# Hybrid block stack: gated mixers, delta rule, retention, feed-forward, 256 tokens

A Trainium2 kernel in Tile, and a series of changes to it. Each change is traced through the code, then its result is given.

The residual stays in SBUF as `st.x`, and weights are streamed by `nc.sync` DMA in chunks that are split into a high and a low float32r part, so that each product is three matmuls accumulated in PSUM. Vector and scalar instructions evacuate each PSUM tile, scale it and write the next operand. A `Mixer` runs its steps in `MIX_ORDER` over views of a few large scratch tiles, while short-lived work goes through pools whose tiles share slots by tag, such as `w2`. In `hg_scores` the decayed score matrix `S` is built level by level: `cum` is referenced to the end of each left half, exponentiated, multiplied by `k` or `q`, and the matmul results are copied into the part of `S` that the level owns. Semaphores are generated from the recorded reads and writes, and a slot passes on once every access to its tile is done.

## The inputs

The reference program's inputs, by name, type and shape:

~~~text
x: float32 [1, 256, 1024]
norm_ffn1: float32 [2, 1024]
ffn1_gate: float32 [2, 1024, 2816]
ffn1_up: float32 [2, 1024, 2816]
ffn1_down: float32 [2, 2816, 1024]
norm_mix: float32 [2, 1024]
w_in: float32 [2, 1024, 3592]
hg_lb: float32 [2, 256]
hg_norm_w: float32 [2, 64]
gd_conv_w: float32 [2, 4, 1536]
gd_a_log: float32 [2, 4]
gd_dt_bias: float32 [2, 4]
gd_norm_w: float32 [2, 128]
rg_conv_w: float32 [2, 4, 256]
rg_conv_b: float32 [2, 256]
rg_wr: float32 [2, 4, 64, 64]
rg_br: float32 [2, 256]
rg_wi: float32 [2, 4, 64, 64]
rg_bi: float32 [2, 256]
rg_lambda: float32 [2, 256]
w_out: float32 [2, 1024, 1024]
norm_ffn2: float32 [2, 1024]
ffn2_gate: float32 [2, 1024, 2816]
ffn2_up: float32 [2, 1024, 2816]
ffn2_down: float32 [2, 2816, 1024]
norm_final: float32 [1024]
p_2: float32 [1, 1, 256, 256]
positions_2: int32 [1, 256]
w_in_2: float32 [1, 1024, 12800]
b_gate_2: float32 [1, 2, 1024]
w_ret_out_2: float32 [1, 2048, 1024]
w_dil_out_2: float32 [1, 512, 1024]
w_o_2: float32 [1, 1024, 1024]
g_pre_mix_2: float32 [1, 1024]
g_post_mix_2: float32 [1, 1024]
g_pre_mlp_2: float32 [1, 1024]
g_post_mlp_2: float32 [1, 1024]
w_up_2: float32 [1, 1024, 4096]
w_down_2: float32 [1, 4096, 1024]
g_pre_ple_2: float32 [1, 1024]
w_ple_gate_2: float32 [1, 1024, 1024]
b_ple_gate_2: float32 [1, 1024]
w_ple_in_2: float32 [1, 256, 1024]
g_post_ple_2: float32 [1, 1024]
~~~

## The kernel

This version passes the check below. Parts that the changes do not touch are left out, as marked.

~~~python
from contextlib import ExitStack
import numpy as np
import concourse.bass as bass
import concourse.tile as tile
from concourse import mybir
F32 = mybir.dt.float32
F32R = mybir.dt.float32r
I32 = mybir.dt.int32
AF = mybir.ActivationFunctionType
ALU = mybir.AluOpType
AX = mybir.AxisListType
P = 128
S = 256
D = 1024
EPS = 1e-6
KC = 2
RS0, RS1, RS2 = 1.876217511, -1.251283910, 0.375067548
class Weights:
    def __init__(self, dram, size):
        self.dram, self.size, self.parts, self.off = dram, size, [], 0
    def of(self, array):
        return Weight(self, array)
    def host(self):
        assert self.off == self.size
        return np.concatenate(self.parts)
class Weight:
    def __init__(self, all_, array):
        self.all, self.array = all_, array
    def chunk(self, k0, nkt, c0, n):
        a = self.all
        part = self.array[k0:k0 + nkt * P, c0:c0 + n].reshape(nkt, P, n).transpose(1, 0, 2)
        a.parts.append(part.reshape(-1))
        o, a.off = a.off, a.off + part.size
        return a.dram[o:a.off].rearrange("(p k c) -> p k c", p=P, k=nkt)
class Ctx:
    def __init__(self, tc, stack):
        self.tc = tc
        self.nc = tc.nc
        pool = lambda name, bufs, **k: stack.enter_context(tc.tile_pool(name=name, bufs=bufs, **k))
# ... lines 40 to 54 left out
        self.ones = self.const.tile([P, P], F32, name="ones")
        nc.vector.memset(self.ones, 1.0)
        self.ident = self.const.tile([P, P], F32, name="ident")
        nc.gpsimd.affine_select(self.ident, self.ones, pattern=[[-1, P]], compare_op=ALU.is_equal,
                                fill=0.0, base=0, channel_multiplier=1)
    def nm(self, s):
        self.n += 1
        return f"{s}_{self.n}"
    def wchunk(self, w, k0, nkt, c0, n, room=None):
        nc = self.nc
        raw = self.raw.tile([P, KC, 512], F32, tag="raw", name=self.nm("raw"))[:, :nkt, :n]
        nc.sync.dma_start(raw, w.chunk(k0, nkt, c0, n))
        if room is None:
            room = tuple(self.wsp.tile([P, KC, 512], F32R, tag=i, name=self.nm(i)) for i in ("wh", "wl"))
        h, l = (a[:, :nkt, :n] for a in room)
        nc.scalar.copy(h, raw)
        nc.vector.tensor_tensor(l, raw, h.bitcast(F32), op=ALU.subtract)
        return h, l
    def mm_tile(self, name="mm"):
        return self.ps_mm.tile([P, 512], F32, tag="mm", name=self.nm(name))
    def x_tile(self, name="x", tag=None):
        if tag is None:
            self.nx += 1
            tag = self.xtags[self.nx % len(self.xtags)]
        return self.ps_x.tile([P, 512], F32, tag=tag, name=self.nm(name))
    def w2(self, name="w"):
        return self.w2p.tile([P, 520], F32, tag="w2", name=self.nm(name))[:, :512]
    def hT_tile(self, j, dtype=None):
        return tuple(self.keep.tile([P, 8, S], F32R, tag=f"hT{i}{j}", name=self.nm("hT")) for i in "hl")
    def scratch(self, which):
        return self.keep.tile([P, 2048], F32, tag=f"hT{which}", name=self.nm("scr"))
    def big(self, name="b"):
        return self.m4.tile([P, 1040], F32, tag="m4", name=self.nm(name))
    def gemm_tok(self, xs, w, kt0, nkt, c0, n, outs=None, first=True, last=True, wk0=0):
        nc = self.nc
        xs = xs if isinstance(xs, list) else [xs]
        if outs is None:
            outs = [self.mm_tile() for _ in range(2)]
        for g in range(0, nkt, KC):
            m = min(KC, nkt - g)
            wh, wl = self.wchunk(w, (wk0 + g) * P, m, c0, n)
            for t in range(2):
                self.mm_tok(outs[t][:, :n], xs, kt0 + g, m, t, wh, wl, first and g == 0, last and g + m == nkt)
        return outs
    def mm_tok(self, o, xs, kt0, m, t, wh, wl, a, z):
        nc = self.nc
        tok = slice(t * P, (t + 1) * P)
        for k in range(m):
            xh, xl = xs[(kt0 + k) // 8]
            kt = (kt0 + k) % 8
            nc.tensor.matmul(o, xh[:, kt, tok], wh[:, k], start=a and k == 0, stop=False)
            nc.tensor.matmul(o, xh[:, kt, tok], wl[:, k], start=False, stop=False)
            nc.tensor.matmul(o, xl[:, kt, tok], wh[:, k], start=False, stop=z and k == m - 1)
# ... lines 108 to 146 left out
    def split(self, h, l, src, scale=None):
        nc = self.nc
        if scale is None:
            nc.scalar.copy(h, src)
            nc.vector.tensor_tensor(l, src, h.bitcast(F32), op=ALU.subtract)
        else:
            nc.scalar.activation(h, src, AF.Copy, scale=scale)
            nc.vector.scalar_tensor_tensor(l, src, scale, h.bitcast(F32), op0=ALU.mult, op1=ALU.subtract)
    def rsqrt(self, out, x, shape, mul=None):
        nc = self.nc
        tl = lambda n: self.small.tile(shape, F32, tag=f"{n}{shape}", name=self.nm(n))
        one = shape == [P, 1]
        y, w, a = tl("rsy"), tl("rsw"), tl("rsa")
        nc.vector.tensor_scalar(y.bitcast(I32), x.bitcast(I32), -0.5, float(0x5f375a86), op0=ALU.mult, op1=ALU.add)
        if one:
            nc.vector.scalar_tensor_tensor(w, y, y, x, op0=ALU.mult, op1=ALU.mult)
# ... lines 163 to 177 left out
class Stream:
    def __init__(self, c, x_dram):
        self.c = c
        nc = c.nc
        self.x = c.keep.tile([P, 2, D], F32, tag="x", name="x_res")
        for t in range(2):
            nc.sync.dma_start(self.x[:, t], x_dram[t * P:(t + 1) * P, :])
    def norm_T(self, wT, extra=None, by_tok=False):
        c, nc = self.c, self.c.nc
        h = c.keep.tile([P, 8, S], F32R, tag="xTh", name=c.nm("xTh"))
        l = c.keep.tile([P, 8, S], F32R, tag="xTl", name=c.nm("xTl"))
        ss = c.small.tile([P, 2, 2], F32, tag="ss", name=c.nm("ss"))
        def squares(half, t):
            nc.scalar.activation(c.w2("junk"), self.x[:, t, half * 512:(half + 1) * 512], AF.Square,
                                 accum_out=ss[:, t, half:half + 1])
            if extra is not None:
                extra(half, t)
        if by_tok:
            for t in range(2):
                tok = slice(t * P, (t + 1) * P)
                for half in range(2):
                    ps = c.x_tile("xtr").rearrange("p (a b) -> p a b", a=4)
# ... lines 200 to 220 left out
        m = c.small.tile([P, 2], F32, tag="m", name=c.nm("m"))
        r = c.small.tile([P, 2], F32, tag="r", name=c.nm("r"))
# ... lines 223 to 226 left out
def hidden_T(c, hT, hc, t, f0, n):
    nc = c.nc
    ps = c.x_tile("htr").rearrange("p (a b) -> p a b", a=4)
    nb = n // P
    for b in range(nb):
        nc.tensor.transpose(ps[:, b], hc[:, b * P:(b + 1) * P], c.ident)
    k0 = f0 // P
    h, l = hT[k0 // 8]
    k0 %= 8
    c.split(h[:, k0:k0 + nb, t * P:(t + 1) * P], l[:, k0:k0 + nb, t * P:(t + 1) * P], ps[:, :nb])
def hidden_split(c, hT, hc, f0, nb):
    k0 = f0 // P
    h, l = hT[k0 // 8]
    k0 %= 8
    c.split(h[:, k0:k0 + nb], l[:, k0:k0 + nb], hc)
def ffn(c, st, wT, wg, wu, wd, F):
# ... lines 243 to 245 left out
    rq = c.small.tile([P, 2], F32, tag="rr", name=c.nm("rr"))
    nc.vector.tensor_scalar(rq, r, 0.25, None, op0=ALU.mult)
    KF = F // P
    hT = [c.hT_tile(j) for j in range((KF + 7) // 8)]
    rb = bc(rbc.unsqueeze(1), [P, 2, S])
    for c0 in range(0, F, 512):
        n = min(512, F - c0)
        g = c.gemm_feat(xs, wg, 8, c0, n)
        gs = []
        for i in range(n // 256):
            gn, th = v2(c.w2("gn"), 2), v2(c.w2("th"), 2)
            nc.vector.tensor_tensor(gn, v2(g[i], 2), rb, op=ALU.mult)
            nc.scalar.activation(th, gn, AF.Tanh, scale=0.5)
            nc.vector.scalar_tensor_tensor(th, th, 1.0, gn, op0=ALU.add, op1=ALU.mult)
            gs.append(th)
        u = c.gemm_feat(xs, wu, 8, c0, n)
        for i in range(n // 256):
            nc.vector.tensor_tensor(gs[i], gs[i], v2(u[i], 2), op=ALU.mult)
            hidden_split(c, hT, gs[i], c0 + 256 * i, 2)
    for c0 in (0, 512):
        o = c.gemm_tok(hT, wd, 0, KF, c0, 512)
        for t in range(2):
            xx = st.x[:, t, c0:c0 + 512]
            nc.vector.scalar_tensor_tensor(xx, o[t], rq[:, t:t + 1], xx, op0=ALU.mult, op1=ALU.add)
CTAB = 1804
LEVELS = (64, 32, 16, 8, 4)
def consts_np():
    i = np.arange(P)
    t, s = i[:, None], i[None, :]
    out = {}
    out["triu"] = (t <= s) * 1.0
    out["sufs"] = (t > s) * 1.0
    out["negm"] = np.where(t > s, -1e30, 0.0)
    own = lambda a: np.stack([a[r, 32 * (r // 32):32 * (r // 32) + 32] for r in range(P)])
    for b in (16, 8, 4, 2, 1):
        m = (t // (2 * b) == s // (2 * b)) & ((t // b) % 2 == 1) & ((s // b) % 2 == 0)
        odd = np.nonzero((i // b) % 2)[0]
        if b in LEVELS:
            out[f"mc{b}"] = m[odd].T * 1.0
        if b > 1:
            out[f"m{b}"] = m * 1.0
        else:
            out["mto1"] = own(m.T * 1.0)
    out["g4"] = ((t // 4 == s // 4) & (t >= s)).T * 1.0
    out["io"] = own(np.eye(P))
    out["q4"] = (i[:, None] // 32 == np.arange(4)) * 1.0
    out["q2"] = (i[:, None] // 32 % 2 == np.arange(2)) * 1.0
    layout, o = {}, 0
    for n, a in out.items():
        layout[n] = (o, a.shape[1])
        o += a.shape[1]
    return np.ascontiguousarray(np.concatenate(list(out.values()), 1).astype(np.float32)), layout
CONST_TAB, CONST_LAYOUT = consts_np()
def bc(ap, shape):
    return ap.broadcast_to(list(shape))
def log1p_small(c, out, e, shape):
    nc = c.nc
    z = c.small.tile(shape, F32, tag=f"lz{shape}", name=c.nm("lz"))
    z2 = c.small.tile(shape, F32, tag=f"lz2{shape}", name=c.nm("lz2"))
    a = c.small.tile(shape, F32, tag=f"la{shape}", name=c.nm("la"))
# ... lines 306 to 314 left out
def softplus(c, out, x, shape):
    nc = c.nc
    e = c.small.tile(shape, F32, tag=f"spe{shape}", name=c.nm("spe"))
    l = c.small.tile(shape, F32, tag=f"spl{shape}", name=c.nm("spl"))
    nc.vector.scalar_tensor_tensor(e, x, -1.0, x, op0=ALU.mult, op1=ALU.max)
    nc.scalar.activation(e, e, AF.Exp, scale=-1.0)
    log1p_small(c, l, e, shape)
    nc.vector.scalar_tensor_tensor(out, x, 0.0, l, op0=ALU.max, op1=ALU.add)
def load_cols(c, col, layout):
    t = c.const.tile([P, col.shape[1]], F32, name="colp")
    c.nc.scalar.dma_start(t, col)
    return {k: t[:, o:o + w] for k, (o, w) in layout.items()}
class MixParams:
    def __init__(self, c, cols, rows, rg_blocks):
# ... lines 329 to 331 left out
        self.row = c.const.tile([P, 2, 2, 4], F32, name="hrows")
        for i, nme in enumerate(("gd_dt_bias", "gd_a_log")):
            nc.sync.dma_start(self.row[:, i], rows[nme].partition_broadcast(P))
        self.nea = c.const.tile([P, 2, 4], F32, name="nea")
        nc.scalar.activation(self.nea, self.row[:, 1], AF.Exp)
        nc.vector.tensor_scalar(self.nea, self.nea, -1.0, None, op0=ALU.mult)
        self.bd = c.const.tile([P, 2, 2, 2, P], F32, name="bd")
        nc.gpsimd.memset(self.bd, 0.0)
        for L in range(2):
            for gi, nme in enumerate(("rg_wr", "rg_wi")):
                w = rg_blocks[nme]
                for b in range(2):
                    nc.sync.dma_start(self.bd[b * 64:(b + 1) * 64, L, gi, :, b * 64:(b + 1) * 64],
                                      w[L, b::2].rearrange("j i o -> i j o"))
        lam = c.const.tile([P, 4], F32, name="nlam")
        self.sp = c.const.tile([P, 4], F32, name="spl")
# ... lines 348 to 350 left out
        self.hb = c.const.tile([P, 8], F32, name="hb")
# ... lines 352 to 354 left out
        e = c.const.tile([P, 4], F32, name="lbe")
        m = c.const.tile([P, 2], F32, name="lbm")
        self.lb = c.const.tile([P, 2], F32, name="lb")
        self.lbc = c.const.tile([P, 2], F32, name="lbc")
# ... lines 359 to 369 left out
def load_consts(c, tab):
    t = c.keep.tile([P, CTAB], F32, tag="ctab", name="ctab")[:, :CONST_TAB.shape[1]]
    c.nc.sync.dma_start(t, tab)
    c.K = {n: t[:, o:o + w] for n, (o, w) in CONST_LAYOUT.items()}
    c.K["ident"] = c.ident
    c.seg = c.const.tile([P, 4, P], F32, name="seg")
    c.nc.vector.memset(c.seg, 1.0)
    c.nc.vector.memset(c.seg[:, :, 0:1], 0.0)
def r_broadcast(c, r):
    nc = c.nc
    ps = c.x_tile("rbc")
    for t in range(2):
        dg = c.small.tile([P, P], F32, tag="dg", name=c.nm("dg"))
        nc.vector.tensor_scalar(dg, c.ident, r[:, t:t + 1], None, op0=ALU.mult)
        nc.tensor.matmul(ps[:, t * P:(t + 1) * P], c.ones, dg, start=True, stop=True)
    o = c.small.tile([P, S], F32, tag="rbcs", name=c.nm("rbcs"))
    nc.scalar.copy(o, ps[:, :S])
    return o
def v2(ap, a):
    return ap.rearrange("p (a b) -> p a b", a=a)
MIX_ORDER = "rg ba k gates dk solve0 hg vg hgs v solve1 hgo both dv1 q dv0 dq z core0 core1 dout out".split()
class Mixer:
    def __init__(self, c, st, prm, w_in, w_out, L):
# ... lines 393 to 396 left out
        self.rh = c.small.tile([P, 2], F32, tag="rh", name=c.nm("rh"))
        c.nc.vector.tensor_scalar(self.rh, self.r, 0.5, None, op0=ALU.mult)
        self.r16 = c.small.tile([P, 2], F32, tag="r16", name=c.nm("r16"))
        c.nc.vector.tensor_scalar(self.r16, self.r, 1.0 / 16, None, op0=ALU.mult)
        self.y = c.hT_tile(0)
        sc = [c.scratch(w).rearrange("p (n h t) -> p n h t", h=4, t=P) for w in ("h1", "l1", "h2", "l2")]
        self.LT = [sc[0][:, i] for i in range(3)]
        self.AT = [sc[0][:, 3], sc[1][:, 0], sc[1][:, 1]]
        self.TT = [sc[1][:, 2], sc[1][:, 3]]
        self.T = [sc[2][:, 0], sc[2][:, 1]]
        self.V = sc[2][:, 2:4]
        self.E = [sc[3][:, i] for i in range(3)]
        rp = [c.rowp.tile([P, D], F32, tag="rowp", name=c.nm("hS")) for _ in range(2)]
        self.S = rp[0].rearrange("p (i t) -> p i t", t=P)
        self.Sx = rp[1][:, :512].rearrange("p (i t) -> p i t", t=P)
        self.Tc = [v2(rp[1][:, i:i + P], 4) for i in range(512, 1024, P)]
        s3 = [c.scratch(w) for w in ("h3", "l3")]
        v3 = lambda t, i, a: t[:, i * 512:(i + 1) * 512].rearrange("p (a b) -> p a b", a=a)
        self.q, self.k, self.cum = (v3(s3[0], i, 2) for i in range(3))
        self.hv, self.hgz = v3(s3[0], 3, 2), v3(s3[1], 0, 2)
        self.sz = s3[1][:, 512:1536].rearrange("p (a b) -> p a b", a=2)
        qb = lambda a: a.rearrange("p (i h t) -> p i h t", i=4, h=2)
        self.qbd = [qb(s3[1][:, 1536:2048]), qb(sc[3][:, 3].rearrange("p a b -> p (a b)"))]
        self.Z, self.og, self.gs = [], [], []
        d = {}
        tok = lambda c0, n: c.gemm_tok(self.xs, self.w, 0, 8, c0, n)
        steps = dict(
            ba=self.proj_ba, gates=self.gates,
            k=lambda: d.update(k=self.conv_feat(1536, 4)),
# ... lines 426 to 441 left out
    def project(self, w_out):
        c, st = self.c, self.st
        out = [[c.mm_tile() for _ in range(2)] for _ in range(2)]
        for i, k0 in enumerate((6, 0, 2, 4)):
            for ch in range(2):
                c.gemm_tok(self.y, w_out, k0, 2, ch * 512, 512, outs=out[ch], first=i == 0, last=i == 3, wk0=k0)
        for ch in range(2):
            for t in range(2):
                xx = st.x[:, t, ch * 512:(ch + 1) * 512]
                c.nc.vector.tensor_tensor(xx, out[ch][t], xx, op=ALU.add)
    def gemm(self, c0, n):
        return self.c.gemm_feat(self.xs, self.w, 8, c0, n)
    def proj_ba(self):
        c, nc = self.c, self.nc
        ps = c.gemm_tok(self.xs, self.w, 0, 8, 2820, 260)
        self.ab = c.small.tile([P, 2, 8], F32, tag="ab", name=c.nm("ab"))
        for t in range(2):
            nc.vector.tensor_scalar(self.ab[:, t], ps[t][:, 252:260], self.r[:, t:t + 1], None, op0=ALU.mult)
        self.z_gate(ps, 260, 252)
    def z_gate(self, ps, f0, n):
        c, nc = self.c, self.nc
        for t in range(2):
            th = c.w2("th")[:, :n]
            nc.scalar.activation(th, ps[t][:, :n], AF.Tanh, scale=self.rh[:, t:t + 1])
            nc.vector.scalar_tensor_tensor(self.sz[:, t, f0:f0 + n], th, 1.0, ps[t][:, :n],
                                           op0=ALU.add, op1=ALU.mult)
    def gates(self):
        c, nc, L = self.c, self.nc, self.L
        sh = [P, 2, 4]
        tl = lambda s, n: c.small.tile(s, F32, tag=n, name=c.nm(n))
# ... lines 472 to 481 left out
        self.g = g
        ps = c.x_tile("cum")
        g8 = g.rearrange("p a b -> p (a b)")
        nc.tensor.matmul(ps[:, 0:8], c.K["triu"], g8, start=True, stop=True)
        nc.tensor.matmul(ps[:, 8:12], c.K["sufs"], g[:, 0], start=True, stop=True)
        self.ncum = tl([P, 12], "ncum")
        nc.vector.tensor_scalar(self.ncum[:, 0:8], ps[:, 0:8], -1.0, None, op0=ALU.mult)
        nc.vector.tensor_copy(self.ncum[:, 8:12], ps[:, 8:12])
        for t in range(2):
            ps = v2(c.x_tile("cumrow"), 4)
            for h in range(4):
                nc.tensor.matmul(ps[:, h], bc(g[:, t, h:h + 1], [P, P]), c.K["triu"], start=True, stop=True)
            for h in range(4):
                nc.vector.scalar_tensor_tensor(self.E[t][:, h], ps[:, h], self.ncum[:, 4 * t + h:4 * t + h + 1],
# ... lines 496 to 500 left out
    def conv_feat(self, c0, blk):
        c, nc = self.c, self.nc
        ps = self.gemm(c0, 512)
        o = c.big("cv")[:, :1024].rearrange("p (b t) -> p b t", b=4)
        w = self.prm.col["gd_conv"][:, self.L * 48:(self.L + 1) * 48]
        for i in range(2):
            xp = c.w2p.tile([P, 520], F32, tag="w2", name=c.nm("xp"))[:, :518].rearrange("p (b t) -> p b t", b=2)
            nc.gpsimd.memset(xp[:, :, 0:3], 0.0)
            nc.vector.tensor_tensor(xp[:, :, 3:259], v2(ps[i], 2), bc(self.rbc.unsqueeze(1), [P, 2, S]), op=ALU.mult)
            wc = lambda tap: w[:, (blk + b) * 4 + tap:(blk + b) * 4 + tap + 1]
            for b2 in range(2):
                b = 2 * i + b2
                nc.scalar.activation(o[:, b], xp[:, b2, 0:S], AF.Copy, scale=wc(0))
            for b2 in range(2):
                b = 2 * i + b2
# ... lines 516 to 522 left out
    def lengths(self, src):
        c, nc = self.c, self.nc
        ps = c.x_tile("ssl")
        for b2 in range(2):
            sq = v2(c.w2("sq"), 2)
            nc.scalar.activation(sq, src[:, 2 * b2:2 * b2 + 2], AF.Square)
            for b in range(2):
                for t in range(2):
                    j = t * 4 + b2 * 2 + b
                    nc.tensor.matmul(ps[:, j:j + 1], sq[:, b, t * P:(t + 1) * P], c.ones[:, 0:1], start=True, stop=True)
        return v2(ps[:, :8], 2)
    BLOCKS = ((0, 0), (1, 1), (0, 1))
    def scores(self, k, src, i):
        c, nc = self.c, self.nc
        sb, tb = self.BLOCKS[i]
        ps = v2(c.x_tile("dS"), 4)
        for h in range(4):
            nc.tensor.matmul(ps[:, h], k[:, h, sb * P:(sb + 1) * P], src[:, h, tb * P:(tb + 1) * P], start=True, stop=True)
        return ps
    def delta_k(self, k):
        c, nc = self.c, self.nc
        tl = lambda n: c.small.tile([P, 2, 4], F32, tag=n, name=c.nm(n))
# ... lines 545 to 552 left out
        for i in range(3):
            for h in range(4):
                nc.scalar.activation(self.E[i][:, h], self.E[i][:, h], AF.Copy, scale=cs[:, self.BLOCKS[i][0], h:h + 1])
            nc.vector.tensor_tensor(self.LT[i], self.scores(k, k, i), self.E[i], op=ALU.mult)
    def delta_v(self, v, t):
        c, nc = self.c, self.nc
        ps = v2(c.x_tile("vT"), 4)
        for h in range(4):
            nc.tensor.transpose(ps[:, h], v[:, h, t * P:(t + 1) * P], c.ident)
        for h in range(4):
            nc.scalar.activation(self.V[:, t, h], ps[:, h], AF.Copy, scale=self.vs[:, t, h:h + 1])
    def delta_q(self, q, k):
        c, nc = self.c, self.nc
        self.qe = c.small.tile([P, 2, 4], F32, tag="qe", name=c.nm("qe"))
        nc.vector.tensor_scalar(self.qe, self.lengths(q), 128 * EPS, 512 * EPS * EPS, op0=ALU.mult, op1=ALU.add)
        for i in range(3):
            nc.vector.tensor_tensor(self.AT[i], self.scores(k, q, i), self.E[i], op=ALU.mult)
    def delta_solve(self, t):
        c, nc, K = self.c, self.nc, self.c.K
        h4 = lambda a: bc(a.unsqueeze(1), [P, 4, a.shape[1]])
        mi = lambda n: K[n].bitcast(I32)
        qd = lambda q: slice(32 * q, 32 * q + 32)
        f = lambda a: a.rearrange("p h t -> p (h t)")
        bank = c.x_tile("sv", "xa")
        ps4 = lambda half, w: bank[:, 256 * half:256 * half + 4 * w].rearrange("p (h w) -> p h w", h=4)
        TTc, Tc = self.Tc[2 * t:2 * t + 2]
        T, TT, LT = self.T[t], self.TT[t], self.LT[t]
        def mm4(o, lhsT, rhs):
            for h in range(4):
                nc.tensor.matmul(o[:, h], lhsT[:, h], rhs[:, h], start=True, stop=True)
        def neg(o, i):
            nc.scalar.activation(o, i, AF.Copy, scale=-1.0)
        LTb, LT32 = (c.ret.tile([P, 4, P], F32, tag="rot", name=c.nm("LTm")) for _ in range(2))
        T64, TT64 = (v2(T[:, i:i + 2].rearrange("p a b -> p (a b)"), 4) for i in (0, 2))
        nc.gpsimd.memset(LTb, 0.0)
        nc.gpsimd.memset(LT32, 0.0)
        for q in range(4):
            neg(LTb[qd(q), :, qd(q)], LT[qd(q), :, qd(q)])
        nc.gpsimd.tensor_copy(TTc, h4(K["io"]))
        for q in range(4):
            nc.vector.copy_predicated(TTc[qd(q)], h4(mi("mto1"))[qd(q)], LTb[qd(q), :, qd(q)])
        nc.vector.transpose(f(Tc), f(TTc))
        for q in (0, 2):
            neg(LT32[qd(q), :, qd(q + 1)], LT[qd(q), :, qd(q + 1)])
        for b in (2, 4, 8, 16):
# ... lines 598 to 601 left out
            q4 = lambda a: a.rearrange("p h (q w) -> p h q w", q=4)
            nc.vector.copy_predicated(q4(pm), q4(h4(mi(f"m{b}"))), bc(ps.unsqueeze(2), [P, 4, 4, 32]))
            pq = ps4(1, 32)
            mm4(pq, pm, TTc)
# ... lines 606 to 609 left out
        PF = LTb
        nc.gpsimd.memset(PF, 0.0)
        for q in (1, 3):
            nc.scalar.copy(PF[qd(q), :, qd(q - 1)], ps[qd(q)])
        pq = ps4(1, 32)
        mm4(pq, PF, TTc)
        for q in range(4):
            nc.scalar.activation(TT[:, :, qd(q)], TTc, AF.Copy, scale=K["q4"][:, q:q + 1])
        for q in range(2):
            nc.scalar.activation(T64[:, :, qd(q)], Tc, AF.Copy, scale=K["q2"][:, q:q + 1])
            nc.scalar.activation(TT64[:, :, qd(q)], TTc, AF.Copy, scale=K["q2"][:, q:q + 1])
        for q in (0, 2):
            nc.vector.transpose(T64[qd(q + 1), :, 0:32], pq[qd(q)])
# ... lines 623 to 626 left out
        PF = LT32
        nc.gpsimd.memset(PF, 0.0)
        neg(PF[64:, :, 0:64], ps[64:])
        pq = ps4(1, 64)
        mm4(pq, PF, TT64)
        nc.scalar.copy(TT[0:64, :, 64:], pq[0:64])
    def delta_core(self, t):
        c, nc = self.c, self.nc
        if t == 1:
            ps = v2(c.x_tile("LZ"), 4)
            for h in range(4):
                nc.tensor.matmul(ps[:, h], self.LT[2][:, h], self.Z[0][:, h], start=True, stop=True)
            nc.vector.tensor_tensor(self.V[:, 1], self.V[:, 1], ps, op=ALU.subtract)
        ps = v2(c.x_tile("Zp"), 4)
        for h in range(4):
            nc.tensor.matmul(ps[:, h], self.TT[t][:, h], self.V[:, t, h], start=True, stop=True)
        z = self.T[t]
        nc.scalar.copy(z, ps)
        self.Z.append(z)
        po = v2(c.x_tile("og"), 4)
        for h in range(4):
            if t == 0:
                nc.tensor.matmul(po[:, h], self.AT[0][:, h], self.Z[0][:, h], start=True, stop=True)
            else:
                nc.tensor.matmul(po[:, h], self.AT[2][:, h], self.Z[0][:, h], start=True, stop=False)
                nc.tensor.matmul(po[:, h], self.AT[1][:, h], self.Z[1][:, h], start=False, stop=True)
        o = self.TT[t]
        nc.scalar.copy(o, po)
        self.og.append(o)
        self.gs.append(self.head_scale(o, t, 4, P, self.qe[:, t]))
    def delta_out(self):
        c, nc = self.c, self.nc
        for t in range(2):
            yt, sz = v2(c.w2("yt"), 4), v2(self.sz[:, t], 4)
            nc.vector.tensor_tensor(yt, self.og[t], sz, op=ALU.mult)
            nc.vector.tensor_tensor(yt, yt, bc(self.gs[t].unsqueeze(2), [P, 4, P]), op=ALU.mult)
            self.y_T(yt, t, 2, 4, self.prm.col["gd_norm_w"][:, self.L:self.L + 1])
    def head_scale(self, po, t, H, dv, e):
        c, nc = self.c, self.nc
        tl = lambda n: c.small.tile([P, H], F32, tag=n, name=c.nm(n), bufs=4)
        sq = v2(c.w2("sqo")[:, :H * dv], H)
        nc.scalar.activation(sq, po, AF.Square)
        ms, rs = tl("hms"), tl("hrs")
        nc.vector.tensor_reduce(ms, sq, axis=AX.X, op=ALU.add)
        nc.vector.scalar_tensor_tensor(ms, ms, 1.0 / dv, e, op0=ALU.mult, op1=ALU.add)
        c.rsqrt(rs, ms, [P, H], self.rh[:, t:t + 1])
        return rs
    def y_T(self, yt, t, k0, nb, w):
        c, nc = self.c, self.nc
        ps = v2(c.x_tile("yT"), 4)
        flat = yt.rearrange("p a b -> p (a b)")
        for b in range(nb):
            nc.tensor.transpose(ps[:, b], flat[:, b * P:(b + 1) * P], c.ident)
        tok = slice(t * P, (t + 1) * P)
        c.split(self.y[0][:, k0:k0 + nb, tok], self.y[1][:, k0:k0 + nb, tok], ps[:, :nb], scale=w)
    def hg_prep(self, ps):
        c, nc, L = self.c, self.nc, self.L
        rb = bc(self.rbc.unsqueeze(1), [P, 2, S])
        x = v2(c.w2("hx"), 2)
        e = v2(c.w2("he"), 2)
# ... lines 687 to 707 left out
        f = lambda a: a.rearrange("p a b -> p (a b)")
        nc.vector.tensor_tensor_scan(f(self.cum), f(c.seg), f(lf), 0.0, op0=ALU.mult, op1=ALU.add)
        qx = v2(c.w2("qx"), 2)
        th = v2(c.w2("th"), 2)
        nc.vector.tensor_tensor(qx, v2(ps[0], 2), rb, op=ALU.mult)
        nc.scalar.activation(th, qx, AF.Tanh, scale=0.5)
        nc.vector.scalar_tensor_tensor(self.q, th, 1.0, qx, op0=ALU.add, op1=ALU.mult)
    def hg_vg(self, ps):
        c, nc = self.c, self.nc
        for t in range(2):
            nc.scalar.activation(self.hv[:, t], ps[t][:, :256], AF.Copy, scale=self.r16[:, t:t + 1])
            th = c.w2("th")[:, :256]
            nc.scalar.activation(th, ps[t][:, 256:], AF.Tanh, scale=self.rh[:, t:t + 1])
            nc.vector.scalar_tensor_tensor(self.hgz[:, t], th, 1.0, ps[t][:, 256:], op0=ALU.add, op1=ALU.mult)
    def hg_scores(self):
        c, nc = self.c, self.nc
        q, k, cum = self.q, self.k, self.cum
        S = self.S
        qd = lambda x: slice(32 * x, 32 * x + 32)
        nc.gpsimd.memset(S, 0.0)
        for z in self.qbd:
            nc.gpsimd.memset(z, 0.0)
        A, B = v2(c.w2("hA"), 2), v2(c.w2("hB"), 2)
        nc.gpsimd.tensor_copy(A[:, :, P:], cum[:, :, P:])
        nc.vector.tensor_tensor(A[:, :, :P], bc(cum[:, :, P - 1:P], [P, 2, P]), cum[:, :, :P], op=ALU.subtract)
        nc.scalar.activation(A, A, AF.Exp)
        nc.vector.tensor_tensor(B[:, :, P:], A[:, :, P:], q[:, :, P:], op=ALU.mult)
        nc.vector.tensor_tensor(B[:, :, :P], A[:, :, :P], k[:, :, :P], op=ALU.mult)
        for par in range(2):
            pp = slice(par * 64, par * 64 + 64)
            ps = v2(c.x_tile("hS"), 4)
            for j in range(2):
                nc.tensor.matmul(ps[:, j], B[pp, j, :P], B[pp, j, P:], start=True, stop=True)
            nc.scalar.copy(self.Sx[:, 2 * par:2 * par + 2], ps[:, 0:2])
        for lv, b in enumerate(LEVELS):
            n = P // (2 * b)
            A = v2(c.w2("hA"), 2)
            f = lambda a: a.rearrange("p j (n two b) -> p (j n) two b", two=2, b=b)
            Av, cv = f(A), f(cum)
            ref = bc(cv[:, :, 0, b - 1:b], [P, 4 * n, b])
            nc.vector.tensor_tensor(Av[:, :, 1], cv[:, :, 1], ref, op=ALU.subtract)
            nc.vector.tensor_tensor(Av[:, :, 0], ref, cv[:, :, 0], op=ALU.subtract)
            nc.scalar.activation(A, A, AF.Exp)
            nc.vector.tensor_tensor(Av[:, :, 0], Av[:, :, 0], f(k)[:, :, 0], op=ALU.mult)
            Q = self.qbd[lv % 2]
            g = lambda a: a.rearrange("p j (t n two b) -> p (j t) n two b", t=2, two=2, b=b)
            for par in range(2):
                pp = slice(par * 64, par * 64 + 64)
                o = Q[pp, :, par].rearrange("p i (n b) -> p i n b", b=b)
                nc.vector.tensor_tensor(o, g(A)[pp, :, :, 1], g(q)[pp, :, :, 1], op=ALU.mult)
            ps = c.x_tile("hS").rearrange("p (i t) -> p i t", i=8)
            for i in range(4):
                nc.tensor.matmul(ps[:, 2 * i:2 * i + 2].rearrange("p h t -> p (h t)"), A[:, i // 2, (i % 2) * P:(i % 2 + 1) * P],
                                 Q[:, i].rearrange("p h t -> p (h t)"), start=True, stop=True)
            if b >= 32:
                for i in range(n):
                    sp = slice(2 * b * i, 2 * b * i + b)
                    nc.scalar.copy(S[sp, :, 2 * b * i + b:2 * b * (i + 1)], ps[sp, :, b * i:b * (i + 1)])
            else:
                nc.vector.copy_predicated(
                    S.rearrange("p i (n two b) -> p i n two b", two=2, b=b)[:, :, :, 1],
                    bc(c.K[f"mc{b}"].bitcast(I32).rearrange("p (n b) -> p n b", b=b).unsqueeze(1), [P, 8, n, b]),
                    ps.rearrange("p i (n b) -> p i n b", b=b))
        A, B, C, Q = (v2(c.w2(n), 2) for n in ("hA", "hB", "hC", "hQ"))
        f4 = lambda a: a.rearrange("p j (n b) -> p (j n) b", b=4)
        nc.vector.tensor_tensor(f4(A), f4(cum), bc(f4(cum)[:, :, 1:2], [P, P, 4]), op=ALU.subtract)
        nc.scalar.activation(C, A, AF.Exp)
        nc.scalar.activation(B, A, AF.Exp, scale=-1.0)
        nc.vector.tensor_tensor(B, B, k, op=ALU.mult)
        nc.vector.tensor_tensor(Q, C, q, op=ALU.mult)
        for par in range(2):
            pp = slice(par * 64, par * 64 + 64)
            ps = v2(c.x_tile("hS"), 4)
            for i in range(4):
                tt = slice((i % 2) * P, (i % 2 + 1) * P)
                nc.tensor.matmul(ps[:, i], B[pp, i // 2, tt], Q[pp, i // 2, tt], start=True, stop=True)
            nc.vector.copy_predicated(S.rearrange("p (i h) t -> p i h t", h=2)[:, :, par],
                                      bc(c.K["g4"].bitcast(I32).unsqueeze(1), [P, 4, P]), ps)
    def hg_out(self):
        c, nc = self.c, self.nc
        tl = lambda n: c.small.tile([P, 2, 4], F32, tag=n, name=c.nm(n))
        sq = v2(c.w2("sqh"), 8)
        pos = []
        for t in range(2):
            po = c.x_tile("oh")[:, :256]
            for h in range(4):
                j, par = h // 2, h % 2
                o = po[:, h * 64:(h + 1) * 64]
                vs = slice(h * 64, (h + 1) * 64)
                if t == 1:
                    nc.tensor.matmul(o, self.Sx[:, 2 * par + j], self.hv[:, 0, vs], start=True, stop=False)
                nc.tensor.matmul(o, self.S[:, (2 * j + t) * 2 + par], self.hv[:, t, vs], start=t == 0, stop=True)
            nc.scalar.activation(sq[:, 4 * t:4 * t + 4], v2(po, 4), AF.Square)
            pos.append(po)
        ms, rs = tl("hgm"), tl("hgr")
        nc.vector.tensor_reduce(ms.rearrange("p t h -> p (t h)"), sq, axis=AX.X, op=ALU.add)
        nc.vector.tensor_scalar(ms, ms, 1.0 / 64, EPS, op0=ALU.mult, op1=ALU.add)
        c.rsqrt(rs, ms, [P, 2, 4])
        nc.vector.tensor_tensor(rs, rs, bc(self.rh.unsqueeze(2), [P, 2, 4]), op=ALU.mult)
        g = self.hgz.rearrange("p t (h d) -> p (t h) d", h=4)
        nc.vector.tensor_tensor(g, g, bc(rs.rearrange("p t h -> p (t h)").unsqueeze(2), [P, 8, 64]), op=ALU.mult)
        for t in range(2):
            yt = c.w2("yth")[:, :256]
            nc.vector.tensor_tensor(yt, pos[t], self.hgz[:, t], op=ALU.mult)
            self.y_T(v2(yt, 4), t, 0, 2, self.prm.col["hg_norm_w"][:, self.L:self.L + 1])
    def rg(self, ps):
        c, nc, L, prm = self.c, self.nc, self.L, self.prm
        rb = bc(self.rbc.unsqueeze(1), [P, 2, S])
        wk = lambda n: v2(c.w2(n), 2)
        xp = c.w2p.tile([P, 520], F32, tag="w2", name=c.nm("rxp"))[:, :518].rearrange("p (b t) -> p b t", b=2)
        gx, g2 = wk("rgx"), wk("rg2")
        nc.gpsimd.memset(xp[:, :, 0:3], 0.0)
        with c.tc.high_priority():
            nc.vector.tensor_tensor(xp[:, :, 3:], v2(ps[0], 2), rb, op=ALU.mult)
# ... lines 822 to 830 left out
        for gi in range(2):
            pg = v2(c.x_tile("rgg"), 2)
            o = wk(f"rth{gi}")
            for b in range(2):
                nc.tensor.matmul(pg[:, b], prm.bd[:, L, gi, b], xc[:, b], start=True, stop=True)
                nc.scalar.activation(o[:, b], pg[:, b], AF.Tanh, scale=0.5,
                                     bias=prm.hb[:, 4 * gi + 2 * L + b:4 * gi + 2 * L + b + 1])
# ... lines 838 to 861 left out
RH, RDK, RDV = 4, 256, 512
def tab2_np():
# ... lines 864 to 871 left out
    q = np.arange(P)[:, None]
    for g, (w, dl) in enumerate(((128, 1), (512, 4), (2048, 16))):
        d = (q + P) - t
        ok = (d >= 0) & (d % dl == 0) & (d <= w)
# ... lines 876 to 887 left out
TWO_PI = 6.283185307179586
C1, C2 = 6.28125, 0.0019350051879882812
C3 = TWO_PI - C1 - C2
MAGIC = 12582912.0
PI = 3.1415925
def sincos(c, ang, sin_o, cos_o, k):
    nc = c.nc
    nc.vector.tensor_scalar(k, ang, 1.0 / TWO_PI, MAGIC, op0=ALU.mult, op1=ALU.add)
    nc.vector.tensor_scalar(k, k, -MAGIC, None, op0=ALU.add)
    for cc in (C1, C2, C3):
        nc.vector.scalar_tensor_tensor(ang, k, -cc, ang, op0=ALU.mult, op1=ALU.add)
    nc.vector.tensor_scalar(cos_o, ang, TWO_PI / 4, None, op0=ALU.add)
    nc.vector.tensor_scalar(k, cos_o, PI, -TWO_PI, op0=ALU.is_gt, op1=ALU.mult)
    nc.vector.tensor_tensor(cos_o, cos_o, k, op=ALU.add)
    for o, i in ((cos_o, cos_o), (sin_o, ang)):
        nc.vector.tensor_scalar(o, i, PI, -PI, op0=ALU.min, op1=ALU.max)
        nc.scalar.activation(o, o, AF.Sin)
class Rope:
    def __init__(self, c, pos_row, pos_col, invf, dfr):
# ... lines 907 to 910 left out
        self.sin = c.const.tile([P, S], F32, name="rsin")
        self.cos = c.const.tile([P, S], F32, name="rcos")
# ... lines 913 to 915 left out
        ci = c.small.tile([P, 2], I32, name="posc")
        cf = c.small.tile([P, 2], F32, name="poscf")
# ... lines 918 to 920 left out
        self.dsin = c.const.tile([P, 16], F32, name="dsin")
        self.dcos = c.const.tile([P, 16], F32, name="dcos")
# ... lines 923 to 925 left out
def row_bcast(c, dram_row, tag="rowp"):
    t = c.rowp.tile([P, D], F32, tag=tag, name=c.nm("rowp"))
    c.nc.sync.dma_start(t, dram_row.partition_broadcast(P))
    return t
class Block2:
    def __init__(self, c, st, prm, a, rope):
        self.c, self.nc, self.st, self.prm, self.a, self.rope = c, c.nc, st, prm, a, rope
        nc = c.nc
        tab = c.keep.tile([P, CTAB], F32, tag="ctab", name="tab2")[:, :TAB2.shape[1]]
        nc.sync.dma_start(tab, a["tab2"])
        self.tab = {k: tab[:, o:o + n] for k, (o, n) in TAB2_LAYOUT.items()}
        self.enter()
        self.mix()
        self.mlp()
        self.ple()
    def enter(self):
        c, nc, st, prm = self.c, self.nc, self.st, self.prm
        wf = row_bcast(c, self.a["norm_final"])
        wT = c.small.tile([P, 8], F32, tag="wfT", name="wfT")
        nc.vector.tensor_tensor(wT, prm.col["norm_final"], prm.col["g_pre_mix_2"], op=ALU.mult)
        ss2 = c.small.tile([P, 2, 2], F32, tag="ss2", name="ss2")
        def second(half, t):
            j = c.w2("xw")
            cs = slice(half * 512, (half + 1) * 512)
            nc.vector.tensor_tensor(j, st.x[:, t, cs], wf[:, cs], op=ALU.mult)
            nc.scalar.activation(j, j, AF.Square, accum_out=ss2[:, t, half:half + 1])
# ... lines 952 to 954 left out
        m = c.small.tile([P, 2], F32, tag="m", name=c.nm("m"))
        r2 = c.small.tile([P, 2], F32, tag="r2", name="r2")
# ... lines 957 to 961 left out
        self.r = c.small.tile([P, 2], F32, tag="rb2", name="rb2")
        nc.vector.tensor_tensor(self.r, r2, r, op=ALU.mult)
        self.rh = c.small.tile([P, 2], F32, tag="rh", name=c.nm("rh"))
        self.r8 = c.small.tile([P, 2], F32, tag="r8", name=c.nm("r8"))
# ... lines 966 to 968 left out
        self.cosr = c.small.tile([P, S], F32, tag="cosr", name="cosr", bufs=1)
        self.sinr = c.small.tile([P, S], F32, tag="sinr", name="sinr", bufs=1)
# ... lines 971 to 985 left out
    def dil_proj(self):
# ... lines 987 to 993 left out
        for g in range(3):
            for c0, dst, rs in ((6144, self.qT, self.r8), (7680, self.kT, self.r)):
                ps = c.gemm_tok(self.xs, self.a["w_in_2"], 0, 8, c0 + g * 512, 512)
                for t in range(2):
# ... lines 998 to 1001 left out
                    rt = c.small.tile([P, 4, 64], F32, tag="rt", name=c.nm("rt"))
# ... lines 1003 to 1020 left out
    def dil_attend(self):
        c, nc = self.c, self.nc
        sm = lambda s, n: c.small.tile(s, F32, tag=n, name=c.nm(n))
        self.ya = [self.dya[:, t * 512:(t + 1) * 512] for t in range(2)]
        room = [c.rowp.tile([P, D], F32, tag="rowp", name=c.nm("at")) for _ in range(2)] + [self.dya[:, 1024:]]
# ... lines 1026 to 1071 left out
    def dil_T(self):
        c, nc = self.c, self.nc
        self.yb = c.hT_tile(2)
        for t in range(2):
            pt = v2(c.x_tile("ybT"), 4)
            for j in range(4):
                nc.tensor.transpose(pt[:, j], self.ya[t][:, j * P:(j + 1) * P], c.ident)
            tok = slice(t * P, (t + 1) * P)
            c.split(self.yb[0][:, 0:4, tok], self.yb[1][:, 0:4, tok], pt)
    def rot_feat(self, c0):
# ... lines 1082 to 1084 left out
        for i in range(2):
            p = v2(ps[i], 2)
            a, b = v2(c.w2("ra"), 2), v2(c.w2("rb"), 2)
            o = c.ret.tile([P, 2, S], F32, tag="rot", name=c.nm("rot"))
# ... lines 1089 to 1094 left out
    def retain(self, h, q, k):
# ... lines 1096 to 1116 left out
        for t in range(2):
# ... lines 1118 to 1123 left out
            ms = c.small.tile([P, 1], F32, tag="rms", name=c.nm("rms"))
            rs = c.small.tile([P, 1], F32, tag="rrs", name=c.nm("rrs"))
# ... lines 1126 to 1160 left out
    def post(self, ps, gp, fac):
        c, nc, st = self.c, self.nc, self.st
        ss = c.small.tile([P, 2, 2], F32, tag="ss", name=c.nm("ss"))
        tl = lambda n: c.small.tile([P, 1], F32, tag=n, name=c.nm(n))
# ... lines 1165 to 1185 left out
    def mlp(self):
        c, nc, st = self.c, self.nc, self.st
        xs, r = st.norm_T(self.prm.col["g_pre_mlp_2"])
        r2 = c.small.tile([P, 2], F32, tag="rr", name=c.nm("rr"))
# ... lines 1190 to 1202 left out
    def ple_in(self):
# ... lines 1204 to 1207 left out
        pT = c.m4.tile([P, 4, S], F32R, tag="m4", name=c.nm("pT"))
# ... lines 1209 to 1219 left out
    def ple(self):
# ... lines 1221 to 1224 left out
        ss = c.small.tile([P, 2, 2], F32, tag="ss", name=c.nm("ss"))
        pg = c.gemm_rows(xs, self.a["w_ple_gate_2"], 8, 3, (0, 1, 2))
        for t in range(2):
# ... lines 1228 to 1237 left out
            m = c.small.tile([P, 1], F32, tag="pm1", name=c.nm("m"))
            rp = c.small.tile([P, 1], F32, tag="pr1", name=c.nm("rp"))
# ... lines 1240 to 1246 left out
def _cols(a, lead):
    a = np.asarray(a)
    a = a.reshape(a.shape[:-1] + (-1, 128))
    return np.moveaxis(a, -1, 0)
# ... lines 1251 to 1267 left out
def block_kernel(tc, a, layout):
    with ExitStack() as stack:
# ... lines 1270 to 1273 left out
        for L in range(2):
            wn = lambda n: cols[n][:, 8 * L:8 * L + 8]
            ffn(c, st, wn("norm_ffn1"), a["ffn1_gate"][L], a["ffn1_up"][L], a["ffn1_down"][L], D_FF)
            if L == 0:
                load_consts(c, a["tab"])
                prm = MixParams(c, cols, a, a)
                fq = c.const.tile([P, 9], F32, name="fq")
# ... lines 1281 to 1286 left out
D_FF = 2816
BY_LAYER = ("ffn1_gate", "ffn1_up", "ffn1_down", "ffn2_gate", "ffn2_up", "ffn2_down", "w_in", "w_out")
ONCE = ("w_in_2", "w_ret_out_2", "w_dil_out_2", "w_o_2", "w_up_2", "w_down_2", "w_ple_gate_2", "w_ple_in_2")
AS_IS = ("gd_dt_bias", "gd_a_log", "rg_wr", "rg_wi")
ROWS = ("norm_final", "g_post_mix_2", "g_post_mlp_2", "b_ple_gate_2", "g_post_ple_2")
def kernel(**inputs):
# ... lines 1293 to 1305 left out
    for n, v in host.items():
        v = np.ascontiguousarray(v)
        arrays[f"in_{n}"] = v
        aps[n] = nc.dram_tensor(f"in_{n}", v.shape, mybir.dt.from_np(v.dtype), kind="ExternalInput").ap()
    aps["out"] = nc.dram_tensor("out_0", (S, D), F32, kind="ExternalOutput").ap()
    size = sum(inp[n].size for n in BY_LAYER + ONCE)
    weights = Weights(nc.dram_tensor("in_weights", (size,), F32, kind="ExternalInput").ap(), size)
# ... lines 1313 to 1322 left out
~~~

## The check

Each version is built for the chip and then run in the instruction-level simulator with its race detector on. The run must end, and the outputs must be finite and agree with the reference within bounds. A version can fail by a data race (a PSUM bank conflict among them), a semaphore race, a deadlock, NaN or inf, wrong values, a read of memory that it has not written, or a refusal by the build. The simulator fills memory that was never written with NaN and refuses most reads of bytes that still belong to an earlier tile. Tile gives a tile its slot at its first write; tiles of one tag take their slots in the order in which the code first writes them, while other ready work may be reordered; a deadlock over slots is found when the kernel is built.

## Change 1, to the kernel above

~~~diff
--- before.py
+++ after.py
@@ -658,8 +658,9 @@
         c, nc = self.c, self.nc
         for t in range(2):
             yt, sz = v2(c.w2("yt"), 4), v2(self.sz[:, t], 4)
-            nc.vector.tensor_tensor(yt, self.og[t], sz, op=ALU.mult)
-            nc.vector.tensor_tensor(yt, yt, bc(self.gs[t].unsqueeze(2), [P, 4, P]), op=ALU.mult)
+            for h in range(4):
+                nc.vector.scalar_tensor_tensor(yt[:, h], self.og[t][:, h], self.gs[t][:, h:h + 1], sz[:, h],
+                                               op0=ALU.mult, op1=ALU.mult)
             self.y_T(yt, t, 2, 4, self.prm.col["gd_norm_w"][:, self.L:self.L + 1])
     def head_scale(self, po, t, H, dv, e):
         c, nc = self.c, self.nc
@@ -715,7 +716,7 @@
     def hg_vg(self, ps):
         c, nc = self.c, self.nc
         for t in range(2):
-            nc.scalar.activation(self.hv[:, t], ps[t][:, :256], AF.Copy, scale=self.r16[:, t:t + 1])
+            nc.vector.tensor_scalar(self.hv[:, t], ps[t][:, :256], self.r[:, t:t + 1], 1.0 / 16, op0=ALU.mult, op1=ALU.mult)
             th = c.w2("th")[:, :256]
             nc.scalar.activation(th, ps[t][:, 256:], AF.Tanh, scale=self.rh[:, t:t + 1])
             nc.vector.scalar_tensor_tensor(self.hgz[:, t], th, 1.0, ps[t][:, 256:], op0=ALU.add, op1=ALU.mult)
~~~

The change folds the two multiplies in `delta_out` into one `scalar_tensor_tensor` per head, and moves the scaled copy into `self.hv` from `nc.scalar` to `nc.vector`, using `self.r` and 1/16. Two things are to be checked: whether column `h` of `self.gs[t]` belongs to head `h` of `self.og[t]` and `sz`, and whether `self.r` still owns its slot when `hg_vg` reads it.

`head_scale` is called with `H` = 4 and `dv` = 128, and `tensor_reduce` runs over the last axis of `sq`, a [P, 4, 128] view of `po` squared. Column h of `ms`, and so of `rs`, therefore comes from the 128 columns of head h. The `po` passed in is `self.TT[t]`, copied from matmuls that wrote one head per `po[:, h]`, and `v2(self.sz[:, t], 4)` cuts its 512 columns the same way. Tag "hrs" has `bufs=4` for the two tiles. Each `yt[:, h]` thus gets og·gs·sz, and h = 0 to 3 fills the 512 columns that `y_T` transposes.

`self.r` is read by the constructor for `self.rh` and `self.r16`, and again by `proj_ba`. The printed allocation of tag "r" is in `norm_T`; `rh`, `r16` and `ab` carry their own tags. A slot passes on only after every access, the new read included, so `hg_vg` sees the norm. Dividing by 16 is exact, so ps·r/16 equals ps·`r16`. `ps[t]` is the instruction's only PSUM tensor input, and both 256-column halves of `self.hv` are still written.

Verdict: it passes the check.

Result: the version passed the check.

## Change 2, to the kernel above

~~~diff
--- before.py
+++ after.py
@@ -757,7 +757,7 @@
                 nc.vector.tensor_tensor(o, g(A)[pp, :, :, 1], g(q)[pp, :, :, 1], op=ALU.mult)
             ps = c.x_tile("hS").rearrange("p (i t) -> p i t", i=8)
             for i in range(4):
-                nc.tensor.matmul(ps[:, 2 * i:2 * i + 2].rearrange("p h t -> p (h t)"), A[:, i // 2, (i % 2) * P:(i % 2 + 1) * P],
+                nc.tensor.matmul(ps[:, 2 * i:2 * i + 2].rearrange("p h t -> p (h t)"), B[:, i // 2, (i % 2) * P:(i % 2 + 1) * P],
                                  Q[:, i].rearrange("p h t -> p (h t)"), start=True, stop=True)
             if b >= 32:
                 for i in range(n):
~~~

The change makes the level matmuls in `hg_scores` take `B`, rather than `A`, as their stationary operand. Two things are to be checked: whether `B` holds, at every level, the decayed `k` that belongs to that level, and whether the `w2` slot of `B` still belongs to it when each level's matmuls read it.

Before the loop `A` is exp(cum) for tokens 128 to 255 and exp(cum_127 − cum) for tokens 0 to 127. `B[:, :, P:]` is then `A` times `q`, and `B[:, :, :P]` is `A` times `k`. Inside `for lv, b in enumerate(LEVELS)` nothing writes or rebinds `B`, so all five levels read this one tile. At b = 64, `Q` holds q_t·exp(cum_t − cum_63). In block 0 each product with `B` carries an extra factor exp(cum_127 − cum_63) inside the sum over features. In block 1, where `i % 2` is 1, the stationary columns are q_s·exp(cum_s), and `k` does not occur at all.

After the loop `A`, `B` and `C` are live together, so `w2` has at least three slots. The early `B` keeps one until the last level's matmul, and the `hA` tiles pass through the others. The reads find written memory that still belongs to `B`; only the contents are wrong. `nc.scalar.copy` and `copy_predicated` put these scores into `S`, which `hg_out` multiplies by `self.hv`, so the output is wrong.

Verdict: it gives wrong values.

Result: the version gave wrong values.

~~~text
output 0 (1, 256, 1024): relative error 6.936e-01 (under 2e-2 is asked for); farthest at (0, 12, 64): 174.0140380859375 for -3.3295376300811768
~~~

## Change 3, to the kernel above

~~~diff
--- before.py
+++ after.py
@@ -268,7 +268,7 @@
             xx = st.x[:, t, c0:c0 + 512]
             nc.vector.scalar_tensor_tensor(xx, o[t], rq[:, t:t + 1], xx, op0=ALU.mult, op1=ALU.add)
 CTAB = 1804
-LEVELS = (64, 32, 16, 8, 4)
+LEVELS = (64, 32, 16, 8, 4, 2, 1)
 def consts_np():
     i = np.arange(P)
     t, s = i[:, None], i[None, :]
@@ -277,12 +277,13 @@
     out["sufs"] = (t > s) * 1.0
     out["negm"] = np.where(t > s, -1e30, 0.0)
     own = lambda a: np.stack([a[r, 32 * (r // 32):32 * (r // 32) + 32] for r in range(P)])
-    for b in (16, 8, 4, 2, 1):
+    for b in LEVELS:
         m = (t // (2 * b) == s // (2 * b)) & ((t // b) % 2 == 1) & ((s // b) % 2 == 0)
         odd = np.nonzero((i // b) % 2)[0]
-        if b in LEVELS:
-            out[f"mc{b}"] = m[odd].T * 1.0
-        if b > 1:
+        out[f"mc{b}"] = m[odd].T * 1.0
+        if b in (32, 64):
+            out[f"mt{b}"] = m.T * -1.0
+        elif b > 1:
             out[f"m{b}"] = m * 1.0
         else:
             out["mto1"] = own(m.T * 1.0)
~~~

The change extends `LEVELS` down to 2 and 1, adds their `mc` masks and new `mt64` and `mt32` tables, and keeps the other `m` masks. Two things are to be checked: whether the enlarged `CONST_TAB` fits in the `CTAB` columns of its tile, and whether `S` holds correct scores after the two added passes of `hg_scores` and the `g4` copy.

`triu`, `sufs` and `negm` take 3 × 128 = 384 columns. Each `mc` table is `m[odd].T` with 64 odd rows, so seven of them take 448. `mt64` and `mt32` take 256, `m16`, `m8`, `m4` and `m2` take 512, and `mto1` takes 32. `g4`, `io`, `q4` and `q2` add 128 + 32 + 4 + 2 = 166. The sum is 1798, within `CTAB` = 1804, and `CONST_LAYOUT` is built from the same widths, so every key finds its own columns. The `m` masks and `mto1` that `delta_solve` reads keep their formulas.

For b = 2 and b = 1, `n` is 32 and 64, and the views of `A`, `Q`, `ps` and the mask split 256, 64, 64 and 64 columns evenly. `Q` alternates over `self.qbd`, writing only the quarters that earlier levels wrote, so the zeros stay. These passes set pairs s < t inside one group of four. The `g4` mask covers every pair s ≤ t of such a group, and its `copy_predicated` comes later on the same bytes of `S`, ordered as a write after a write. `S` ends with the `g4` scores there, and the other positions are untouched.

Verdict: it passes the check.

Result: the version passed the check.

## Change 4, to the kernel above

~~~diff
--- before.py
+++ after.py
@@ -741,14 +741,14 @@
             nc.scalar.copy(self.Sx[:, 2 * par:2 * par + 2], ps[:, 0:2])
         for lv, b in enumerate(LEVELS):
             n = P // (2 * b)
-            A = v2(c.w2("hA"), 2)
+            A, B = v2(c.w2("hA"), 2), v2(c.w2("hB"), 2)
             f = lambda a: a.rearrange("p j (n two b) -> p (j n) two b", two=2, b=b)
-            Av, cv = f(A), f(cum)
+            Av, Bv, cv = f(A), f(B), f(cum)
             ref = bc(cv[:, :, 0, b - 1:b], [P, 4 * n, b])
             nc.vector.tensor_tensor(Av[:, :, 1], cv[:, :, 1], ref, op=ALU.subtract)
             nc.vector.tensor_tensor(Av[:, :, 0], ref, cv[:, :, 0], op=ALU.subtract)
             nc.scalar.activation(A, A, AF.Exp)
-            nc.vector.tensor_tensor(Av[:, :, 0], Av[:, :, 0], f(k)[:, :, 0], op=ALU.mult)
+            nc.vector.tensor_tensor(Bv[:, :, 0], Av[:, :, 0], f(k)[:, :, 0], op=ALU.mult)
             Q = self.qbd[lv % 2]
             g = lambda a: a.rearrange("p j (t n two b) -> p (j t) n two b", t=2, two=2, b=b)
             for par in range(2):
~~~

The change gives each level in `hg_scores` its own `hB` tile and writes the product with `k` there instead of in place in `A`. Two things are to be checked: whether the stationary operand that the level matmuls read contains the product with `k`, and whether the `w2` tag has slots for a second tile per level.

At each level `nc.scalar.activation(A, A, AF.Exp)` leaves exp(ref − cum_s) in the even halves of `A` and exp(cum_t − ref) in the odd halves. The product with `f(k)[:, :, 0]` now goes to `Bv[:, :, 0]`. The matmul still names `A[:, i // 2, (i % 2) * P:(i % 2 + 1) * P]` as its stationary operand, and no later line writes `k` into `A`. With `Q` = q_t·exp(cum_t − ref), `ps` receives the sum of q_t·exp(cum_t − cum_s) over a head's 64 features, with no `k` in it. The pair s = 0, t = 12 is taken from level 8, and level 64 fills rows 0 to 63 against columns 64 to 127. Only pairs inside one group of four are rewritten under `g4`.

The code before the loop already holds an `hA` and an `hB` tile together, so `w2` has room for two. Each level's `B` has one access, its write, after which its slot is free. Its unwritten odd half is never read, since `A, B, C, Q` rebinds the name. Nothing stalls and no NaN enters, but `hg_out` multiplies `self.hv` by scores that lack `k`, so the values are wrong.

Verdict: it gives wrong values.

Result: the version gave wrong values.

~~~text
output 0 (1, 256, 1024): relative error 6.014e-01 (under 2e-2 is asked for); farthest at (0, 21, 507): 172.84886169433594 for 19.225297927856445
~~~

## Change 5, to the kernel above

~~~diff
--- before.py
+++ after.py
@@ -415,8 +415,6 @@
         self.q, self.k, self.cum = (v3(s3[0], i, 2) for i in range(3))
         self.hv, self.hgz = v3(s3[0], 3, 2), v3(s3[1], 0, 2)
         self.sz = s3[1][:, 512:1536].rearrange("p (a b) -> p a b", a=2)
-        qb = lambda a: a.rearrange("p (i h t) -> p i h t", i=4, h=2)
-        self.qbd = [qb(s3[1][:, 1536:2048]), qb(sc[3][:, 3].rearrange("p a b -> p (a b)"))]
         self.Z, self.og, self.gs = [], [], []
         d = {}
         tok = lambda c0, n: c.gemm_tok(self.xs, self.w, 0, 8, c0, n)
@@ -725,8 +723,6 @@
         S = self.S
         qd = lambda x: slice(32 * x, 32 * x + 32)
         nc.gpsimd.memset(S, 0.0)
-        for z in self.qbd:
-            nc.gpsimd.memset(z, 0.0)
         A, B = v2(c.w2("hA"), 2), v2(c.w2("hB"), 2)
         nc.gpsimd.tensor_copy(A[:, :, P:], cum[:, :, P:])
         nc.vector.tensor_tensor(A[:, :, :P], bc(cum[:, :, P - 1:P], [P, 2, P]), cum[:, :, :P], op=ALU.subtract)
@@ -739,26 +735,26 @@
             for j in range(2):
                 nc.tensor.matmul(ps[:, j], B[pp, j, :P], B[pp, j, P:], start=True, stop=True)
             nc.scalar.copy(self.Sx[:, 2 * par:2 * par + 2], ps[:, 0:2])
-        for lv, b in enumerate(LEVELS):
+        for b in LEVELS:
             n = P // (2 * b)
-            A = v2(c.w2("hA"), 2)
+            A, B = v2(c.w2("hA"), 2), v2(c.w2("hB"), 2)
             f = lambda a: a.rearrange("p j (n two b) -> p (j n) two b", two=2, b=b)
-            Av, cv = f(A), f(cum)
+            Av, Bv, cv = f(A), f(B), f(cum)
             ref = bc(cv[:, :, 0, b - 1:b], [P, 4 * n, b])
             nc.vector.tensor_tensor(Av[:, :, 1], cv[:, :, 1], ref, op=ALU.subtract)
             nc.vector.tensor_tensor(Av[:, :, 0], ref, cv[:, :, 0], op=ALU.subtract)
             nc.scalar.activation(A, A, AF.Exp)
-            nc.vector.tensor_tensor(Av[:, :, 0], Av[:, :, 0], f(k)[:, :, 0], op=ALU.mult)
-            Q = self.qbd[lv % 2]
-            g = lambda a: a.rearrange("p j (t n two b) -> p (j t) n two b", t=2, two=2, b=b)
-            for par in range(2):
-                pp = slice(par * 64, par * 64 + 64)
-                o = Q[pp, :, par].rearrange("p i (n b) -> p i n b", b=b)
-                nc.vector.tensor_tensor(o, g(A)[pp, :, :, 1], g(q)[pp, :, :, 1], op=ALU.mult)
+            nc.vector.tensor_tensor(Bv[:, :, 0], Av[:, :, 0], f(k)[:, :, 0], op=ALU.mult)
+            nc.vector.tensor_tensor(Bv[:, :, 1], Av[:, :, 1], f(q)[:, :, 1], op=ALU.mult)
             ps = c.x_tile("hS").rearrange("p (i t) -> p i t", i=8)
-            for i in range(4):
-                nc.tensor.matmul(ps[:, 2 * i:2 * i + 2].rearrange("p h t -> p (h t)"), A[:, i // 2, (i % 2) * P:(i % 2 + 1) * P],
-                                 Q[:, i].rearrange("p h t -> p (h t)"), start=True, stop=True)
+            for j in range(2):
+                for t in range(2):
+                    for par in range(2):
+                        pp = slice(par * 64, par * 64 + 64)
+                        Bt = B[pp, j, t * P:(t + 1) * P]
+                        nc.tensor.matmul(ps[:, (2 * j + t) * 2 + par].rearrange("p (n b) -> p n b", b=b), Bt,
+                                         Bt.rearrange("p (n two b) -> p n two b", two=2, b=b)[:, :, 1],
+                                         start=True, stop=True)
             if b >= 32:
                 for i in range(n):
                     sp = slice(2 * b * i, 2 * b * i + b)
@@ -775,14 +771,14 @@
         nc.scalar.activation(B, A, AF.Exp, scale=-1.0)
         nc.vector.tensor_tensor(B, B, k, op=ALU.mult)
         nc.vector.tensor_tensor(Q, C, q, op=ALU.mult)
-        for par in range(2):
-            pp = slice(par * 64, par * 64 + 64)
+        for j in range(2):
             ps = v2(c.x_tile("hS"), 4)
-            for i in range(4):
-                tt = slice((i % 2) * P, (i % 2 + 1) * P)
-                nc.tensor.matmul(ps[:, i], B[pp, i // 2, tt], Q[pp, i // 2, tt], start=True, stop=True)
-            nc.vector.copy_predicated(S.rearrange("p (i h) t -> p i h t", h=2)[:, :, par],
-                                      bc(c.K["g4"].bitcast(I32).unsqueeze(1), [P, 4, P]), ps)
+            for t in range(2):
+                for par in range(2):
+                    pp = slice(par * 64, par * 64 + 64)
+                    tt = slice(t * P, (t + 1) * P)
+                    nc.tensor.matmul(ps[:, 2 * t + par], B[pp, j, tt], Q[pp, j, tt], start=True, stop=True)
+            nc.vector.copy_predicated(S[:, 4 * j:4 * j + 4], bc(c.K["g4"].bitcast(I32).unsqueeze(1), [P, 4, P]), ps)
     def hg_out(self):
         c, nc = self.c, self.nc
         tl = lambda n: c.small.tile([P, 2, 4], F32, tag=n, name=c.nm(n))
~~~

The change drops `self.qbd` and computes the scores with 64-partition matmuls on `B`, both `par` halves writing one `ps`. Two things are to be checked: whether matmuls from the two partition halves may write the same `ps` bank without a wait between them, and whether each product's index in `ps` matches the `S` block into which it is copied.

`ps` is a [P, 512] fp32 tile: 2048 bytes per partition, one PSUM bank. At b = 64 with j = t = 0, `par` = 0 takes `Bt` from partitions 0 to 63 and writes `ps[:, 0]`; the next matmul, `par` = 1, takes partitions 64 to 127 and writes `ps[:, 1]`. Each stationary operand has 64 rows and 128 columns, so both outputs cover all 128 partitions of that bank. They follow each other on `nc.tensor` with no wait between, and the Trainium skill's page on TensorE says that matmuls on different row groups overlap, starting about 4 ns apart. Its PSUM page says that writes from different row tiles of one tiling mode into one bank and quadrant collide, and that software must order them.

The indices do agree: (2j + t)·2 + par is what `hg_out` reads, and 4j + 2t + par is the same number in the `g4` part. That part also alternates `par` within one `ps`, a second instance of the fault. Its `B` is a later `w2` tile, first written after the level tiles, and the b = 64 pair comes first in the code.

Verdict: it fails with a data race.

Result: the version failed with a data race.

~~~text
PsumBankConflict: PSUM bank conflict (core 0): PE WRITE(hS_460_3114) and the earlier PE WRITE(hS_460_3114) both use PSUM bank 4, partitions 0-31, and nothing orders them: the earlier instruction is PE instruction #1814 and engine PE is only synchronized with PE instructions through #1800. PSUM collision: two Tensor Engine matmuls from different row tiles (stationary operands at SBUF partitions 0 and 64, tiling mode 64x128) write the same PSUM bank quadrant (partitions 0-127 and 0-127) without ordering. The PE array runs different row tiles of one tiling mode concurrently; on trn2 this is NRT error 1004 (PSUM_COLLISION) at 4 or more fp32 columns per matmul and silently wrong sums at 1-2 columns. Order the two with a semaphore wait, or put them on different banks. (neuron-cc's scheduler fences such pairs, in a pass concourse does not run; Tile serializes the accesses to each PSUM bank.)
[cut]
~~~
